# A change to a kernel

A Trainium2 kernel in raw Bass. Each change is traced through the code before it is run; then its result is given, and at the end why.

## The inputs

From the reference program:

~~~python
D_MODEL = 1024
BATCH = 1
SEQ = 512
DEPTH = 1
HEAD_DIM = 64
BRANCH_W = D_MODEL // 4
N_BRANCH = 4
N_HEADS = BRANCH_W // HEAD_DIM
SC_K = 3
SB_BLOCK = 128
SSM_GROUPS = 2
SSM_STATE = 64
SSM_CONV_K = 4
SSM_CHUNK = 256
SSM_CONV_DIM = BRANCH_W + 2 * SSM_GROUPS * SSM_STATE
MOBA_BLOCK = 256
MOBA_TOPK = 3
MOBA_QCHUNK = 128
SEQ_MULTIPLE = 256
FFN_HIDDEN = ((8 * D_MODEL + 3 * 256 - 1) // (3 * 256)) * 256
RMS_EPS = 1e-6
W_A_IN = 3 * BRANCH_W
W_B_IN = 3 * BRANCH_W
W_C_IN = BRANCH_W + SSM_CONV_DIM + N_HEADS
W_D_IN = 3 * BRANCH_W
W_G_IN = N_BRANCH * D_MODEL
IN_SPLITS = [W_A_IN, W_A_IN + W_B_IN, W_A_IN + W_B_IN + W_C_IN,
             W_A_IN + W_B_IN + W_C_IN + W_D_IN]
N_IN = W_A_IN + W_B_IN + W_C_IN + W_D_IN + W_G_IN
CHUNK = 64
EPS = 1e-6
ATT_HEADS = 16
ATT_KV_HEADS = 2
ATT_GROUP = ATT_HEADS // ATT_KV_HEADS
ATT_WIDTH = ATT_HEADS * HEAD_DIM
KV_WIDTH = ATT_KV_HEADS * HEAD_DIM
WINDOW = 128
WINDOW_CHUNKS = WINDOW // CHUNK
ROPE_THETA = 500000.0
def setup_inputs(seed=0):
    out = dict(first_inputs(seed))
    for name, value in second_inputs(seed + 1).items():
        if name != "x":
            out[name + "_2"] = value
    return out
def setup_inputs(seed=0):
    import zlib
    import numpy as np
    out = dict(_drawn_inputs(seed))
    spreads = {}
    factors = {'ssm_conv_b': 4.486,
     'ssm_norm_g': 6.155,
     'norm2_g': 4.616,
     'final_g': 2.75,
     'norm_g_2': 3.039,
     'b_merge_2': 24.563,
     'att_sinks_2': 64.0,
     'sg_b_2': 2.889,
     'sg_ln_g_2': 8.0,
     'sg_ln_b_2': 28.96}
    for name, (base, spread) in spreads.items():
        noise = np.random.default_rng([zlib.crc32(name.encode()), seed]).standard_normal(out[name].shape)
        drawn = base * np.exp(spread * noise) if base else spread * noise
        out[name] = __import__('jax').numpy.asarray(drawn.astype(out[name].dtype))
    for name, factor in factors.items():
        out[name] = (out[name] * factor).astype(out[name].dtype)
    return out
~~~

## The kernel

This version passes the check below. Parts that the changes do not touch are left out, as marked.

~~~python
import numpy as np
import concourse.bass as bass
from concourse import mybir
from contextlib import ExitStack
SEQ, DM = 512, 1024
P = 128
KD = DM // P
TT = SEQ // P
HEADS, DH = 4, 64
BW = HEADS * DH
FFN = 2816
FT = FFN // P
FFN_PARTS = (8, 8, 6)
EPS = 1e-6
NEG = -1e30
UC = 256
# ... lines 17 to 35 left out
RBANK = [(0, 0), (1, 0), (2, 0), (1, 384)]
QREG = [(1152, 128), (896, 256), (512, 384), (0, 512)]
# ... lines 38 to 44 stand in the diff
    AX = mybir.AxisListType
    EXP_LN, EXP_TANH = "natural_log_exp_and_others", "exp_and_others"
    ctx = ExitStack()
    with ctx:
        base = (nc.sbuf_base + 31) // 32 * 32
        def place(name, shape, kb, dt=f32):
            return nc.alloc_sbuf_tensor_at(name, shape, dt, offset=base + int(kb * KB))
        sems = {}
        def sem(name):
            if name not in sems:
                sems[name] = ctx.enter_context(nc.semaphore(name))
            return sems[name]
# ... lines 57 to 67 left out
        sml = place("sml", [P, 256], 113)
        R = place("R", [P, SEQ], 114)
        Z0 = 116.0
# ... lines 71 to 126 left out
        cs2 = place("cs2", [P, 2, SEQ], 48)
# ... lines 128 to 131 left out
        sgh = place("sgh", [P, KD, SEQ], Z0, f32r)
        sgl = place("sgl", [P, KD, SEQ], Z0 + 16, f32r)
# ... lines 134 to 139 stand in the diff
        za = place("za", [P, 4, SEQ], Z0 + 56)
        za_last = place("za_last", [P, 2, SEQ], Z0 + 28)
        k2 = place("k2", [P, 2, SEQ], Z0 + 64)
        v2 = place("v2", [P, TT, GW], Z0 + 68)
        wp = place("wp", [P, 3, 2, 256], Z0 + 70)
# ... lines 145 to 148 left out
        zb = place("zb", [P, 2, SEQ], Z0 + 68)
        sgt = place("sgt", [P, 2, SEQ], Z0 + 72)
# ... lines 151 to 157 stand in the diff
        g4t = place("g4t", [P, 2, SEQ], D0 + 1.5)
# ... lines 159 to 172 left out
        def pcol(name, i, n=1):
            return prm[:, PAR[name][0] + i:PAR[name][0] + i + n]
        ss = sml[:, 0:4]
        rcol = sml[:, 4:8]
# ... lines 177 to 187 left out
        mls = sml[:, 140:144]
        mrl = sml[:, 144:148]
        wmx = sml[:, 148:154]
        wnm = sml[:, 154:160]
        wls = sml[:, 160:166]
        wes = sml[:, 166:172]
        bns = sml[:, 172:220]
# ... lines 195 to 204 stand in the diff
            return ap.bitcast(f32)
        def outer(row):
            return row.rearrange("p (c q) -> p c q", q=P)[:, 0::3, :]
        def halves(bank, row):
            return (outer(row), outer(bank[0:64, :])), (row[:, P:3 * P], bank[64:P, P:3 * P])
        def head_rows(h):
            return slice(64 * (h % 2), 64 * (h % 2) + 64)
# ... lines 212 to 214 left out
        def cols(w, c0, n, k0=0, k=KD):
# ... lines 216 to 227 left out
        n_e0 = _n
        n_qz = n_e0 + 1
        n_vs = n_qz + 8
        n_ga = n_vs + 4
        n_uz = n_ga + 8
        n_gs = n_uz + 8
        n_o2 = n_gs + 8
        N_UNITS = n_o2 + 4
        def tiles_before(n):
            return 2 * n + 2 * min(max(n - n_b0, 0), N_B)
        def raw_count(n):
            def dmas(m):
                return 2 if n_b0 <= m < n_c0 or n_d0 <= m <= n_e0 else 1
            return 16 * sum(dmas(m) for m in range(n % 2, n + 1, 2))
        block = ctx.enter_context(nc.Block())
        @block.sync
        def _(sp):
            sp.dma_start(ident, cst1[:, 0:P]).then_inc(sem("start_in"), 16)
            sp.dma_start(prm[:, :], par).then_inc(sem("start_in"), 16)
# ... lines 247 to 249 left out
            def load(n, src, dst=None):
                sp.dma_start(raw[:, n % 2] if dst is None else dst, src).then_inc(sem(f"raw_in{n % 2}"), 16)
            def slot_free(n):
                if n >= 2:
                    sp.wait_ge(sem("lo_done"), 2 * (n - 1))
            a_cols = (IN_XA, IN_BG, IN_CG, IN_X, IN_BC, IN_Z, IN_QD, IN_KD, IN_VD, IN_QB, IN_KB, IN_VB)
            for n, c in enumerate(a_cols):
                slot_free(n)
                load(n, cols(w_in, c, UC))
                if n == 0:
                    for q in range(4):
                        load_x(q)
                    sp.dma_start(c1[:, P:], cst1[:, P:]).then_inc(sem("c1_in"), 16)
                if n == 1:
                    sp.dma_start(wdt_in[:, :, :], cols(w_in, IN_DT, HEADS)).then_inc(sem("wdt_in"), 16)
            def stream(n0, count, sources):
                with sp.Fori(0, count // 2) as i:
                    for j in range(2):
# ... lines 268 to 271 left out
                        sp.wait_ge(sem("lo_done"), 2 * u + 2 * (n0 - 1))
                        for src, dst in parts:
                            sp.dma_start(dst, src).then_inc(sem(f"raw_in{slot}"), 16)
# ... lines 275 to 278 left out
            for q, br in enumerate(ORDER):
                stream(n_b0 + 4 * q, 4, both(tiles_of(w_in, IN_G + br * DM), tiles_of(w_branch[br], 0, 0, 2, raw_b)))
            stream(n_c0, 4, both(tiles_of(w_o, 0)))
            sp.wait_ge(sem("tile_done"), tiles_before(n_c0))
            sp.dma_start(cs2[:, :, :], cst2a.rearrange("p (a s) -> p a s", a=2)).then_inc(sem("c2_in"), 16)
# ... lines 284 to 290 stand in the diff
                                                  for c, at in ((0, 0), (FFN, P))])
                half = part // 2
                stream(n0 + part, 4, both(tiles_of(w_down, 0, h0, half), tiles_of(w_down, 0, h0 + half, part - half, raw, half)))
            slot_free(n_e0)
            for k in (0, 4):
                load(n_e0, cols(w_in2, I2_K, UC, k, 4), raw[:, n_e0 % 2, k:k + 4])
            sp.wait_ge(sem("tile_done"), tiles_before(n_e0))
            sp.dma_start(sgw[:, :, :], sg_w.rearrange("g i j -> i g j")).then_inc(sem("sgw_in"), 16)
            def stream_pairs(n0, first, second):
                with sp.Fori(0, 4) as p:
                    for j, (w, c0) in enumerate((first, second)):
# ... lines 302 to 304 left out
                        sp.wait_ge(sem("lo_done"), 4 * p + 2 * (n0 + j - 1))
                        sp.dma_start(raw[:, slot], src).then_inc(sem(f"raw_in{slot}"), 16)
# ... lines 307 to 312 left out
            for t in range(TT):
                if t == 1:
                    sp.wait_ge(sem("out_act"), 1)
                else:
                    sp.wait_ge(sem("out_dve"), max(t, 1))
                sp.dma_start(out[t * P:(t + 1) * P, :], ot[:, t, :]).then_inc(sem("o_out"), 16)
            sp.wait_ge(sem("o_out"), 64)
# ... lines 320 to 352 left out
        for st, at in enumerate((24, 33)):
            MIX.setdefault(at, []).append(("swap", st))
# ... lines 355 to 357 left out
        @block.tensor
        def _(pe):
            mm = nc.tensor.matmul
            def gemm_fm(T, n, s, xh, xl, kts, col, first, whi_=whi, wlo_=wlo, hook=None, ready=None, turn=None):
                bank = G[T % 4] if isinstance(T, int) else G[T[1]]
                Tv = T if isinstance(T, int) else T[0]
                if not isinstance(T, int) or T >= 4:
                    pe.wait_ge(sem("tile_free"), Tv - 3)
                else:
                    pe.wait_ge(sem("xg_kept"), T + 1)
                if first:
                    pe.wait_ge(sem("hi_done"), n + 1)
                half = (3 * kts // 2 + 1) // 2
                for k in range(kts):
# ... lines 372 to 377 left out
                    mm(bank[:, :], w, xh[:, k, :], start=(k == 0), stop=False)
                    mm(bank[:, :], w, xl[:, k, :], start=False, stop=False)
                    if hook and k == half - 1:
# ... lines 381 to 383 left out
                for k in range(kts):
                    last = mm(bank[:, :], wlo_[:, s, k, col:col + P], xh[:, k, :], start=False, stop=(k == kts - 1))
                last.then_inc(sem("tile_done"), 1)
            def gemm_tm(T, n, c0, w_cols, per_bank, hook=None):
                bank, s = G[T % 4], n % 2
                pe.wait_ge(sem("tile_free"), T - 3)
                pe.wait_ge(sem("hi_done"), n + 1)
                pe.wait_ge(sem("lo_done"), 2 * n + 2)
                for i in range(per_bank):
                    t = i if per_bank == TT else (T % 2) * per_bank + i
                    o = bank[:, i * w_cols:(i + 1) * w_cols]
                    for k in range(KD):
                        w, tok = slice(c0, c0 + w_cols), slice(t * P, (t + 1) * P)
                        mm(o, hh[:, k, tok], whi[:, s, k, w], start=(k == 0), stop=False)
                        mm(o, hl[:, k, tok], whi[:, s, k, w], start=False, stop=False)
                        last = mm(o, hh[:, k, tok], wlo[:, s, k, w], start=False, stop=(k == KD - 1))
# ... lines 400 to 476 left out
            def st_mn(g):
# ... lines 478 to 480 left out
                mm(M[1][:, :], ones, msq[:, g, :], start=True, stop=True).then_inc(sem("ysum_ps"), 1)
            def st_mo1(h):
                if h == 0:
                    pe.wait_ge(sem("tile_free"), tiles_before(9))
# ... lines 485 to 520 left out
                    pe.wait_ge(sem("tile_free"), tiles_before(12))
# ... lines 522 to 584 left out
            for f, (n0, part, h0) in enumerate(ffn_units):
                if f == 0:
                    gemm_fm(tiles_before(n0), n0, n0 % 2, hh, hl, KD, 0, True, ready=("h2_lo", 0))
                    pe.wait_ge(sem("acc0"), KD)
                    mm(M[0][:, :], ones, acc0[:, :], start=True, stop=True).then_inc(sem("norm_ps"), 1)
# ... lines 590 to 603 left out
            mm(M[1][:, :], ones, acc2[:, :], start=True, stop=True).then_inc(sem("norm_ps"), 1)
# ... lines 605 to 614 left out
            def turn_keys():
                pe.wait_ge(sem("rcol_read"), 1)
                pe.wait_ge(sem("tile_free"), tiles_before(n_e0) + 2)
# ... lines 618 to 623 left out
            def w_scores(s):
                m, c = s // TT, s % TT
                if s % 8 == 0:
# ... lines 627 to 641 stand in the diff
                pe.wait_ge(sem("w_p"), s + 1)
                if s >= 1:
                    pe.wait_ge(sem("w_pt"), s)
                for h in range(2):
                    for kb_ in keys_of(c):
                        last = nc.tensor.transpose(M[2][:, (2 * h + kb_) * P:(2 * h + kb_ + 1) * P],
                                                   wp[:, s % 3, h, kb_ * P:(kb_ + 1) * P], ident)
                last.then_inc(sem("w_t"), 1)
            def w_values(s):
                m, c = s // TT, s % TT
                pe.wait_ge(sem("w_pt"), s + 1)
                if c == 0 and m >= 1:
                    pe.wait_ge(sem("w_o"), m)
                kv = m // 4
# ... lines 656 to 729 left out
        def _(act):
# ... lines 731 to 743 left out
            def link(ins):
                links[0] += 1
                ins.then_inc(sem("act_link"), 1)
                act.wait_ge(sem("act_link"), links[0])
# ... lines 748 to 755 left out
            for m in range(KD):
                act.wait_ge(sem("xT_ps"), m + 1)
                fn(hh[:, m, :], (G + M)[m][:, :], ACT.Copy, scale=pcol("g1", m)).then_inc(sem("h_hi"), 1)
# ... lines 759 to 762 left out
            for t in range(TT):
                if t >= 1:
                    act.wait_ge(sem("ss"), t)
                fn(sqjunk[:, :], xtm[:, t, :], ACT.Square, accum_out=ss[:, t:t + 1]).then_inc(sem("ss"), 1)
            act.wait_ge(sem("ss"), TT)
            rsqrt(rcol, ss, DM).then_inc(sem("rcol"), 1)
            fn(ealog, pcol("alog", 0, 4), ACT.Exp).then_inc(sem("ealog"), 1)
# ... lines 770 to 773 left out
            def st_dtT():
                act.wait_ge(sem("dt_abs"), 1)
                fn(dta, dta, ACT.Exp, scale=-1.0).then_inc(sem("dt_exp"), 1)
# ... lines 777 to 783 left out
            def st_mh1(h):
                act.wait_ge(sem("seg"), h + 1)
                fn(dec[:, :], dec[:, :], ACT.Exp).then_inc(sem("decay"), 1)
# ... lines 787 to 818 left out
            def st_st1(h):
# ... lines 820 to 827 left out
                fn(stl[:, :], stl[:, :], ACT.Exp, scale=-1.0).then_inc(sem("st_exp"), 1)
                act.wait_ge(sem("st_exp"), h + 1)
                fn(stl[:, :], stl[:, :], ACT.Ln, bias=1.0).then_inc(sem("st_ln"), 1)
# ... lines 831 to 835 left out
            def st_st2(h):
                act.wait_ge(sem("st_arg"), h + 1)
                fn(stl[:, :], stl[:, :], ACT.Exp).then_inc(sem("st_we"), 1)
            def st_st3(h):
                out_hi(M[3], "st_o", yh[0], "yb_hi", h)
            def st_swap(st):
                if st == 0:
                    act.wait_ge(sem("yc_lo"), 2)
                    act.wait_ge(sem("tile_free"), tiles_before(8))
                else:
                    act.wait_ge(sem("mo_s"), HEADS)
                    act.wait_ge(sem("tile_free"), tiles_before(11))
                for half, whole in ((qs, (qd, qb)[st]), (ks, (kd, kb)[st])):
                    for to in (0, 64):
                        act.dma_start(half[to:to + 64, :, :], whole[64 - to:P - to, :, :]).then_inc(sem("swapped"), 16)
# ... lines 851 to 867 left out
                            act.wait_ge(sem("tile_free"), tiles_before(5) + i - 3)
# ... lines 869 to 879 left out
            for i in range(N_B):
                n = n_b0 + i
                for j in range(2):
# ... lines 883 to 885 left out
                    act.wait_ge(sem("tile_free"), tiles_before(n) + 2 * j + 1)
                    sigmoid(gt[:, t % 2, :], gt[:, t % 2, :], 0.5).then_inc(sem("gate"), 1)
                    if i // 4 == 3:
                        m = t - 24
                        act.wait_ge(sem("m_sum"), m + 1)
                        fn(mh[:, m, :], merged[:, m, :], ACT.Copy, scale=0.5).then_inc(sem("m_hi"), 1)
                    run_mix(stages, 24 + t)
            for p in range(4):
                for j in range(2):
# ... lines 895 to 897 left out
                    act.wait_ge(sem("tile_free"), tiles_before(n_c0) + m + 1)
# ... lines 899 to 901 left out
                    fn(hh[:, m, :], xT[:, m, :], ACT.Copy, scale=pcol("g2", m)).then_inc(sem("h2_hi"), 1)
            act.preload_act_table_set(EXP_LN)
            act.wait_ge(sem("norm_ps"), 1)
            rsqrt(R[:, :], M[0][:, :], DM).then_inc(sem("R2"), 1)
            for f, (n0, part, h0) in enumerate(ffn_units):
# ... lines 907 to 910 left out
                        act.wait_ge(sem("tile_free"), 4 * i + tiles_before(n) + 1)
# ... lines 912 to 917 left out
                for m in range(KD):
# ... lines 919 to 921 left out
                    act.wait_ge(sem("tile_free"), tiles_before(n) + m % 2 + 1)
# ... lines 923 to 925 left out
                    fn(sq2[:, m % 2, :], xT[:, m, :], ACT.Square, scale=pcol("fg", m)).then_inc(sem("sq12"), 1)
                    fn(hh[:, m, :], xT[:, m, :], ACT.Copy, scale=fgng[:, m:m + 1]).then_inc(sem("h3_hi"), 1)
# ... lines 928 to 931 left out
            fn(r2[:, :], r1[:, :], ACT.Exp, scale=-1.0).then_inc(sem("r1_sq"), 1)
            act.wait_ge(sem("r1_sq"), 1)
            fn(r1[:, :], r1[:, :], ACT.Exp, scale=-0.5).then_inc(sem("r1"), 1)
            act.wait_ge(sem("n3_var"), 1)
            rsqrt(r2[:, :], r2[:, :], DM).then_inc(sem("r2"), 1)
            act.preload_act_table_set(EXP_TANH)
# ... lines 938 to 949 stand in the diff
                    act.wait_ge(sem("w_v"), s - 1)
# ... lines 951 to 956 left out
            def w_out(s):
                if s % TT == TT - 1:
                    m = s // TT
                    act.wait_ge(sem("w_o"), m + 1)
                    fn(ath[:, m, :], att_t[:, :], ACT.Copy).then_inc(sem("at_hi"), 1)
            def w_slot(limit):
# ... lines 963 to 967 left out
                if 0 <= i - 3 < STEPS:
                    w_turned(i - 3)
                if i < STEPS:
                    w_exp(i)
                pos[0] += 1
            def swap_halves(tiles, T):
# ... lines 974 to 981 stand in the diff
                    act.wait_ge(sem("za"), m - 1)
                sigmoid(za_e[:, m % 2, :], za_tile(m)).then_inc(sem("za_e"), 1)
            swap_halves(1, tiles_before(n_e0) + 1)
            for p in range(4):
                n = n_qz + 2 * p
                lim = W_PER * p
                for u in range(2):
                    for j in range(2):
                        w_slot(lim)
                        if j == 0:
                            if u == 1:
                                swap_halves(2, tiles_before(n) + 2)
                            split(n + u + 1)
                            w_slot(lim)
                        if u == 1 and j == 1:
                            attention_gate(2 * p)
# ... lines 998 to 1008 left out
            for t in range(TT):
                act.wait_ge(sem("tile_free"), tiles_before(n_vs + 4))
                fn(vg[:, t, :], vg[:, t, :], ACT.Gelu).then_inc(sem("vs_act"), 1)
            act.wait_ge(sem("ln_var"), 1)
            fn(lrs, lrs, ACT.Sqrt).then_inc(sem("ln_rs"), 1)
            def gates(n0, buf, i0, bias0):
                for p in range(4):
                    for u in range(2):
                        if n0 != n_ga or p + u > 0:
                            split(n0 + 2 * p + u + 1)
                        if u == 0:
                            for j in range(2):
                                m = 2 * p + j
                                act.wait_ge(sem("tile_free"), tiles_before(n0 + 2 * p) + j + 1)
                                fn(buf[:, j, :], buf[:, j, :], ACT.Sigmoid, bias=pcol("bm", bias0 + m)).then_inc(sem("gm_act"), 1)
# ... lines 1024 to 1033 left out
                    act.wait_ge(sem("tile_free"), tiles_before(n) + j + 1)
# ... lines 1035 to 1037 left out
                    act.wait_ge(sem("tile_free"), tiles_before(n + 1) + j + 1)
# ... lines 1039 to 1053 left out
                    act.wait_ge(sem("tile_free"), tiles_before(n_o2) + m + 1)
# ... lines 1055 to 1061 left out
            rsqrt(rcol, M[0][:, 0:TT], DM).then_inc(sem("R4"), 1)
            act.wait_ge(sem("R4"), 1)
            act.wait_ge(sem("o_copied"), KD)
            fn(ot[:, 1, :], ot[:, 1, :], ACT.Copy, scale=rcol[:, 1:2]).then_inc(sem("out_act"), 1)
        @block.vector
        def _(dve):
            v = nc.vector
            tt, ts, stt = v.tensor_tensor, v.tensor_scalar, v.scalar_tensor_tensor
            links = [0]
            def link(ins):
                links[0] += 1
                ins.then_inc(sem("dve_link"), 1)
                dve.wait_ge(sem("dve_link"), links[0])
            def tile_ready(T):
                dve.wait_ge(sem("tile_done"), T + 1)
            def scaled(T, dst, scale=None):
                tile_ready(T)
                if scale is None:
                    ins = tt(dst, G[T % 4][:, :], R[:, :], ALU.mult)
                else:
                    ins = stt(out=dst, in0=G[T % 4][:, :], scalar=scale, in1=R[:, :], op0=ALU.mult, op1=ALU.mult)
                ins.then_inc(sem("tile_free"), 1)
                dve.wait_ge(sem("tile_free"), T + 1)
            def scaled_tm(T, dsts, w):
                tile_ready(T)
                for i, (t, dst) in enumerate(dsts):
                    last = ts(dst, G[T % 4][:, i * w:(i + 1) * w], rcol[:, t:t + 1], None, ALU.mult)
                last.then_inc(sem("tile_free"), 1)
            dve.wait_ge(sem("start_in"), 32)
            for m in range(KD):
# ... lines 1092 to 1094 left out
                for g in {0: (0,), KD - 1: (1, 2, 3)}.get(m, ()):
                    v.tensor_copy(xT[:, g, :], G[g][:, :]).then_inc(sem("xg_kept"), 1)
            ts(half_c, pcol("cw", 0, 20), 0.5, None, ALU.mult)
            tt(fgng, pcol("fg", 0, 8), pcol("ng2", 0, 8), ALU.mult)
            dve.wait_ge(sem("rcol"), 1)
# ... lines 1100 to 1118 left out
            def silu_out(i, dst, val):
                dve.wait_ge(sem("sig"), i + 1)
                stt(out=dst, in0=etmp[:, :], scalar=1.0, in1=val, op0=ALU.add, op1=ALU.mult).then_inc(sem("silu"), 1)
# ... lines 1122 to 1130 left out
            def st_dt():
                dve.wait_ge(sem("dt_ps"), 1)
                tt(dtf[:, :], M[0][:, :], R[:, :], ALU.mult).then_inc(sem("dt_f"), 1)
            def st_dtT():
# ... lines 1135 to 1154 left out
                stt(out=adt.rearrange("p (t h) -> p t h", h=HEADS), in0=dtv.rearrange("p (t h) -> p t h", h=HEADS), scalar=-1.0,
                    in1=ealog.unsqueeze(1).broadcast_to((P, TT, HEADS)), op0=ALU.mult, op1=ALU.mult).then_inc(sem("adt"), 1)
            def spread(h):
# ... lines 1158 to 1161 left out
                wide = a.broadcast_to((P, TT, P))
                link(v.tensor_copy(adtb[:, :, :], wide))
                tt(adtb_l[:, :, :], wide, as_f32(adtb[:, :, :]), ALU.subtract).then_inc(sem("adtb"), 1)
# ... lines 1165 to 1214 left out
            def st_mo1(h):
# ... lines 1216 to 1227 left out
                ts(mnm, mmx, -1.0, None, ALU.mult).then_inc(sem("mo_nm"), 1)
# ... lines 1229 to 1303 left out
            for i in range(N_B):
                n, br = n_b0 + i, i // 4
                for j in range(2):
# ... lines 1307 to 1309 left out
                    tt(g, G[T % 4][:, :], R[:, :], ALU.mult).then_inc(sem("tile_free"), 1)
# ... lines 1311 to 1314 left out
                            .then_inc(sem("tile_free"), 1)
                    else:
                        stt(out=g, in0=g, scalar=1.0, in1=G[(T + 1) % 4][:, :], op0=ALU.add, op1=ALU.mult)\
                            .then_inc(sem("tile_free"), 1)
                        dve.wait_ge(sem("tile_free"), T + 2)
# ... lines 1320 to 1329 left out
            def accumulate(acc, sq, m, name):
                if m == 0:
                    v.tensor_copy(acc[:, :], sq[:, 0, :]).then_inc(sem(name), 1)
                else:
                    dve.wait_ge(sem(name), m)
                    tt(acc[:, :], acc[:, :], sq[:, m % 2, :], ALU.add).then_inc(sem(name), 1)
            def add_residual(T, m):
                tile_ready(T)
                tt(xT[:, m, :], xT[:, m, :], G[T % 4][:, :], ALU.add).then_inc(sem("tile_free"), 1)
# ... lines 1339 to 1346 left out
            def hidden_pair(i, n0, h0, before):
                for j in range(2):
# ... lines 1349 to 1352 left out
                    tt(fg_t[:, s, :], G[T % 4][:, :], R[:, :], ALU.mult).then_inc(sem("tile_free"), 1)
                    dve.wait_ge(sem("tile_done"), 4 * i + T + 2)
                    tt(fu_t[:, s, :], G[(T + 1) % 4][:, :], R[:, :], ALU.mult).then_inc(sem("tile_free"), 1)
                    dve.wait_ge(sem("tile_free"), 4 * i + T + 2)
                    dve.wait_ge(sem("gate_act"), 2 * i + h0 + j + 1)
                    tt(fu_t[:, s, :], fu_t[:, s, :], fg_t[:, s, :], ALU.mult).then_inc(sem("dve_link"), 1)
                    dve.wait_ge(sem("dve_link"), 4 * i + before + 2 * j + 1)
                    ts(flat(ah), fu_t[:, s, :], 1.0, None, ALU.mult).then_inc(sem("dve_link"), 1)
                    dve.wait_ge(sem("dve_link"), 4 * i + before + 2 * j + 2)
                    tt(flat(al), fu_t[:, s, :], as_f32(flat(ah)), ALU.subtract).then_inc(sem("act_lo"), 1)
            for f, (n0, part, h0) in enumerate(ffn_units):
# ... lines 1364 to 1367 left out
                if f < len(FFN_PARTS) - 1:
                    with dve.Fori(0, 2) as i:
                        for q in range(4):
                            tile = xT[:, bass.ds(4 * i + q, 1), :].rearrange("p a s -> p (a s)")
                            dve.wait_ge(sem("tile_done"), 4 * i + T0 + q + 1)
                            tt(tile, tile, G[(T0 + q) % 4][:, :], ALU.add).then_inc(sem("tile_free"), 1)
                    dve.wait_ge(sem("tile_free"), T0 + KD)
# ... lines 1375 to 1384 left out
            link(v.memset(rope_t[:, :, :], 0.0))
            dve.wait_ge(sem("r1_sq"), 1)
            tt(r2[:, :], M[1][:, :], r2[:, :], ALU.mult).then_inc(sem("n3_var"), 1)
            dve.wait_ge(sem("r1"), 1)
# ... lines 1389 to 1398 stand in the diff
                last = stt(out=xT[:, m, :], in0=xT[:, m, :], scalar=pcol("fg", m), in1=r1[:, :], op0=ALU.mult, op1=ALU.mult)
            link(last)
            dve.wait_ge(sem("rcol_ps"), 1)
            v.tensor_copy(rcol, M[2][:, :].rearrange("p (t c) -> p t c", t=TT)[:, :, 0]).then_inc(sem("rcol_read"), 1)
            dve.wait_ge(sem("wT_ps"), 1)
            for b in range(2):
                last = v.tensor_copy(wT[:, 4 * b:4 * b + 4, :].rearrange("p g i -> p (g i)"), M[b][:, :])
# ... lines 1406 to 1451 stand in the diff
                    m = s // TT
                    dve.wait_ge(sem("w_v"), s + 1)
                    tt(att_t[:, :], M[3][:, :], za_tile(m), ALU.mult).then_inc(sem("w_o"), 1)
# ... lines 1455 to 1459 left out
            def w_slot(limit):
# ... lines 1461 to 1474 stand in the diff
                    dve.wait_ge(sem("za_e"), m + 1)
                    stt(out=za_tile(m), in0=za_e[:, m % 2, :], scalar=1.0, in1=za_tile(m), op0=ALU.add, op1=ALU.mult)\
                        .then_inc(sem("za"), 1)
                dve.wait_ge(sem("za"), 2 * p + 2)
            for p in range(4):
                n = n_qz + 2 * p
                lim = W_PER * p
                for u in range(2):
                    for j in range(2):
                        m, T = 2 * p + j, tiles_before(n + u) + j
                        w_slot(lim)
# ... lines 1486 to 1492 stand in the diff
                        tile_ready(T)
# ... lines 1494 to 1501 stand in the diff
                            gate_attention(p - 1)
            for p in range(4):
                n = n_vs + p
                for j in range(2):
                    T = tiles_before(n) + j
                    w_slot(STEPS)
                    w_slot(STEPS)
                    tile_ready(T)
                    for i in range(2):
                        t = (T % 2) * 2 + i
                        last = ts(vg[:, t, p * UC:(p + 1) * UC], G[T % 4][:, i * UC:(i + 1) * UC], rcol[:, t:t + 1], None, ALU.mult)
                    last.then_inc(sem("tile_free"), 1)
                    dve.wait_ge(sem("tile_free"), T + 1)
                    if p == 0 and j == 1:
                        gate_attention(3)
            while pos[0] < STEPS + 5:
                w_slot(STEPS)
            def layer_norm_stats():
# ... lines 1520 to 1528 left out
                v.reciprocal(lrs, lrs).then_inc(sem("ln_var"), 1)
                dve.wait_ge(sem("ln_rs"), 1)
            def layer_norm(t):
                link(ts(vg[:, t, :], vg[:, t, :], mv[:, 2 * t:2 * t + 1], lrs[:, t:t + 1], ALU.subtract, ALU.mult))
                link(tt(vg[:, t, :], vg[:, t, :], lng[:, :], ALU.mult))
                tt(vg[:, t, :], vg[:, t, :], lnb[:, :], ALU.add).then_inc(sem("vb_ready"), 1)
            def gates(n0, buf, second):
                for p in range(4):
# ... lines 1537 to 1543 left out
                    for j in range(2):
# ... lines 1545 to 1547 left out
                        if not second:
                            tt(y2[:, m, :], G[T % 4][:, :], buf[:, j, :], ALU.mult).then_inc(sem("tile_free"), 1)
                            dve.wait_ge(sem("tile_free"), T + 1)
                        else:
                            tt(buf[:, j, :], G[T % 4][:, :], buf[:, j, :], ALU.mult).then_inc(sem("tile_free"), 1)
                            dve.wait_ge(sem("tile_free"), T + 1)
                            tt(y2[:, m, :], y2[:, m, :], buf[:, j, :], ALU.add).then_inc(sem("y2_sum"), 1)
# ... lines 1555 to 1557 left out
            for p in range(4):
# ... lines 1559 to 1563 left out
                for j in range(2):
# ... lines 1565 to 1567 left out
                    ins = tt(d.rearrange("p (t i) -> p t i", t=TT), M[m % 2][:, :].rearrange("p (t i) -> p t i", t=TT),
                             bsb[:, m, :].unsqueeze(1).broadcast_to((P, TT, P)), ALU.add)
                    ins.then_inc(sem("mixed"), 1)
# ... lines 1571 to 1578 left out
            for m in range(KD):
                T = tiles_before(n_o2) + m
                add_residual(T, m)
                dve.wait_ge(sem("tile_free"), T + 1)
                if m >= 2:
                    dve.wait_ge(sem("o_ps"), m - 1)
                ts(fo[:, m % 2, :], xT[:, m, :], pcol("fg2", m), None, ALU.mult).then_inc(sem("fo"), 1)
# ... lines 1586 to 1589 left out
            for t in (0, 2, 3):
                ts(ot[:, t, :], ot[:, t, :], rcol[:, t:t + 1], None, ALU.mult).then_inc(sem("out_dve"), 1)
def constants():
    i = np.arange(P)
    f = np.float32
    upper = np.concatenate([(i[:, None] <= i[None, :]).astype(f), np.ones((P, 3 * P), f)], 1)
    cst1 = np.concatenate([np.eye(P, dtype=f), upper, (i[:, None] < i[None, :]).astype(f),
                           (i[:, None] > i[None, :]).astype(f),
                           np.where(i[None, :] > i[:, None], f(NEG), f(0)).astype(f)], 1)
    half = 8
    inv = f(500000.0) ** (-(np.arange(half, dtype=f) * f(2.0)) / f(16))
# ... lines 1601 to 1616 stand in the diff
    import concourse.bacc as bacc
    from concourse.bass_utils import run_bass_kernel_spmd
    col = lambda a: np.asarray(a).reshape(-1, P).T
    row = lambda a: np.broadcast_to(np.asarray(a).reshape(1, -1), (P, np.asarray(a).size))
    par = np.ascontiguousarray(np.concatenate([
        col(norm1_g), col(conv_a_w), col(ssm_conv_w), col(ssm_conv_b), col(ssm_norm_g),
# ... lines 1623 to 1632 stand in the diff
    }
    arrays = {k: np.ascontiguousarray(v) for k, v in arrays.items()}
    nc = bacc.Bacc("TRN2", target_bir_lowering=False, num_devices=1)
    ins = [nc.dram_tensor(k, v.shape, mybir.dt.from_np(v.dtype), kind="ExternalInput").ap() for k, v in arrays.items()]
    out = nc.dram_tensor("out", (SEQ, DM), mybir.dt.float32, kind="ExternalOutput").ap()
    build_program(nc, *ins, out)
    r = run_bass_kernel_spmd(nc, [arrays], core_ids=[0])
    return np.asarray(r.results[0]["out"]).reshape(1, SEQ, DM)
~~~

## The check

Each version is built for the chip and then run in the instruction-level simulator with its race detector on. The run must end, and the outputs must be finite and agree with the reference within bounds. A version can fail by a data race, a semaphore race, a deadlock, NaN or inf, wrong values, a read of memory that it has not written, or a refusal by the build. The simulator fills memory that was never written with NaN and refuses most reads of bytes that still belong to an earlier tile. The race detector takes semaphore waits and drains, with what follows from them, as order. Queue order serves between TensorE's matmuls and transposes, except in the row-tile case below; on another engine it does not order a compute instruction's write after an earlier compute instruction's read, whatever the distance. It also counts as data races, when nothing orders them, two engines on one PSUM bank and 32-partition quadrant, reads included; two matmuls from different row tiles of one tiling mode into one bank and quadrant; and two Pool instructions in which different Q7 cores both read or both write the same 16 partitions, the cores being counted from each operand's start partition. A wait on an engine's compute instruction covers its earlier compute instructions. Most reads of SBUF or PSUM bytes last written under another tensor's name are refused, padding included.

## Change 1, to the kernel above

~~~diff
--- before.py
+++ after.py
@@ -38,7 +38,7 @@
 QBANK = [(1, 384), (2, 0), (1, 0), (0, 0)]
 BANKS = [(0, 512, 0), (1, 512, 512), (2, 256, 0)]
 RUNS = [(0, 0, 0, 512), (1, 0, 512, 384), (2, 0, 896, 256), (1, 384, 1152, 128)]
-def build_program(nc, x, par, cst1, cst2a, cst2b, w_in, w_branch, w_o, w_gu, w_down, w_in2, sg_w, sg_b, ln_g,
+def build_program(nc, x, par, cst1, cst2a, w_in, w_branch, w_o, w_gu, w_down, w_in2, sg_w, sg_b, ln_g,
                   ln_b, w_ao, w_so, w_o2, out):
     f32, f32r = mybir.dt.float32, mybir.dt.float32r
     ALU, ACT = mybir.AluOpType, mybir.ActivationFunctionType
@@ -134,6 +134,7 @@
         vg = place("vg", [P, TT, DM], Z0 + 32)
         rope_q = place("rope_q", [P, 2, SEQ], Z0 + 32)
         rope_t = place("rope_t", [P, 2, SEQ], Z0 + 36)
+        rope_s = place("rope_s", [P, 2, SEQ], Z0 + 40)
         za_e = place("za_e", [P, 2, SEQ], Z0 + 12)
         y2 = place("y2", [P, KD, SEQ], Z0 + 48)
         q2 = place("q2", [P, 4, SEQ], Z0 + 48)
@@ -151,7 +152,6 @@
         y2h = place("y2h", [P, KD, SEQ], Z0 + 32, f32r)
         y2l = place("y2l", [P, KD, SEQ], Z0 + 64, f32r)
         D0 = Z0 + 82.25
-        perm = place("perm", [P, P + 256], D0)
         bsb = place("bsb", [P, 8, P], D0 + 1.5)
         wT = place("wT", [P, 8, P], D0 + 5.5)
         sgw = place("sgw", [P, 8, P], Z0 + 70)
@@ -195,10 +195,18 @@
         mv = sml[:, 220:228]
         lrs = sml[:, 228:232]
         half_c = sml[:, 232:252]
+        less_sink = sml[:, 132:148]
         one_of_32 = sml[:, 252:256]
         G = [ctx.enter_context(nc.psum_tensor(f"gemm{i}", [P, 512], f32)) for i in range(4)]
-        M = [ctx.enter_context(nc.psum_tensor(f"mix{i}", [P, 512], f32)) for i in range(4)]
+        mix01 = ctx.enter_context(nc.psum_tensor("mix01", [P, 1024], f32))
+        M = [mix01[:, 0:512], mix01[:, 512:1024]] + [ctx.enter_context(nc.psum_tensor(f"mix{i}", [P, 512], f32)) for i in (2, 3)]
         STEPS, W_PER = KD * TT, 6
+        def w_bank(s):
+            return mix01[:, :].rearrange("p (h c) -> p h c", h=2)[:, :, 256 * (s % 2):256 * (s % 2) + 192]
+        def w_cols(s, i):
+            return mix01[:, 464 + 16 * (s % 2) + 4 * i:464 + 16 * (s % 2) + 4 * i + 2]
+        def w_from(s):
+            return 64 if s % TT == 0 else 0
         def za_tile(m):
             return za[:, m % 4, :] if m < 6 else za_last[:, m - 6, :]
         def as_f32(ap):
@@ -284,7 +292,6 @@
             sp.dma_start(lng[:, :], ln_g.partition_broadcast(P)).then_inc(sem("c2_in"), 16)
             sp.dma_start(lnb[:, :], ln_b.partition_broadcast(P)).then_inc(sem("c2_in"), 16)
             sp.wait_ge(sem("m_lo"), KD)
-            sp.dma_start(perm[:, :], cst2b).then_inc(sem("c2_in"), 16)
             sp.dma_start(bsb[:, :, :].rearrange("p g i -> p (g i)"), sg_b.partition_broadcast(P)).then_inc(sem("c2_in"), 16)
             for n0, part, h0 in ffn_units:
                 stream(n0, part, lambda u, slot: [(cols(w_gu, (u + h0) * P + c, P), raw[:, slot, :, at:at + P])
@@ -627,15 +634,17 @@
                     pe.wait_ge(sem("q_ready"), s // 8 + 1)
                 if s == 0:
                     pe.wait_ge(sem("k_ready"), 1)
-                if s >= 1:
-                    pe.wait_ge(sem("w_s"), s)
+                if s >= 2:
+                    pe.wait_ge(sem("w_p"), s - 1)
                 kv = m // 4
-                for h in range(2):
-                    r = slice(64 * h, 64 * h + 64)
-                    k0 = max(c - 1, 0) * P
-                    o = P if c == 0 else 0
-                    last = mm(M[h][:, o:256], q2[r, m % 4, c * P:(c + 1) * P], k2[r, kv, k0:(c + 1) * P],
-                              start=True, stop=True)
+                for i in range(2):
+                    n = 2 * c + i
+                    k0 = max(n - 2, 0)
+                    lo = 64 * (k0 + 2 - n)
+                    for h in range(2):
+                        r = slice(64 * h, 64 * h + 64)
+                        last = mm(w_bank(s)[64 * i:64 * i + 64, h, lo:192], q2[r, m % 4, n * 64:n * 64 + 64],
+                                  k2[r, kv, k0 * 64:n * 64 + 64], start=True, stop=True)
                 last.then_inc(sem("w_ps"), 1)
             def w_turn(s):
                 m, c = s // TT, s % TT
@@ -938,12 +947,13 @@
             pos = [0]
             def w_exp(s):
                 act.wait_ge(sem("w_nm"), s + 1)
-                b = 2 * (s % 3)
-                c0 = P if s % TT == 0 else 0
+                b, m = 2 * (s % 3), s // TT
                 for h in range(2):
-                    fn(wp[:, s % 3, h, c0:256], wp[:, s % 3, h, c0:256], ACT.Exp, bias=wnm[:, b + h:b + h + 1],
-                       accum_out=wls[:, b + h:b + h + 1])
-                fn(wes[:, b:b + 2], wes[:, b:b + 2], ACT.Exp).then_inc(sem("w_e"), 1)
+                    p = w_bank(s)[:, h, w_from(s):]
+                    fn(p, p, ACT.Exp, bias=wnm[:, b + h:b + h + 1], accum_out=wls[:, b + h:b + h + 1])
+                for h in range(2):
+                    last = fn(w_cols(s, 1)[:, h:h + 1], pcol("sink", 2 * m + h), ACT.Exp, bias=wnm[:, b + h:b + h + 1])
+                last.then_inc(sem("w_e"), 1)
             def w_turned(s):
                 act.wait_ge(sem("w_t"), s + 1)
                 if s >= 2:
@@ -974,8 +984,12 @@
                 act.wait_ge(sem("tile_free"), T)
                 for r in (0, 64):
                     for a, b in ((0, 8), (8, 0)):
-                        act.dma_start(rope_t[r + a:r + a + 8, 0:tiles, :], rope_q[r + b:r + b + 8, 0:tiles, :])\
-                            .then_inc(sem("rope_in"), 16)
+                        if tiles == 2:
+                            act.dma_start(rope_t[r + a:r + a + 8, :, :], rope_s[r + b:r + b + 8, :, :]).then_inc(sem("rope_in"), 16)
+                        else:
+                            for kv in range(2):
+                                act.dma_start(rope_t[r + a:r + a + 8, kv, :], rope_s[64 * kv + b:64 * kv + b + 8, 0, :])\
+                                    .then_inc(sem("rope_in"), 16)
             def attention_gate(m):
                 act.wait_ge(sem("tile_free"), tiles_before(n_qz + m // 2 * 2 + 1) + m % 2 + 1)
                 if m >= 2:
@@ -1389,10 +1403,19 @@
             dve.wait_ge(sem("r2"), 1)
             tt(R[:, :], r1[:, :], r2[:, :], ALU.mult).then_inc(sem("R3"), 1)
             T = tiles_before(n_e0)
-            dve.wait_ge(sem("c2_in"), 80)
+            dve.wait_ge(sem("c2_in"), 64)
             tile_ready(T)
             dve.wait_ge(sem("R3"), 1)
-            tt(rope_q[:, 0, :], G[T % 4][:, :], R[:, :], ALU.mult).then_inc(sem("tile_free"), 1)
+            for i in range(2):
+                last = tt(cs2[:, i, :], cs2[:, i, :], R[:, :], ALU.mult)
+            link(last)
+            stt(out=rope_s[:, 0, :], in0=G[T % 4][:, :], scalar=DH ** -0.5, in1=cs2[:, 1, :], op0=ALU.mult, op1=ALU.mult)
+            for kv in range(2):
+                for half in range(2):
+                    r = slice(64 * kv, 64 * kv + 64)
+                    last = stt(out=k2[64 * half:64 * half + 64, kv, :], in0=G[T % 4][r, :], scalar=DH ** -0.5, in1=cs2[r, 0, :],
+                               op0=ALU.mult, op1=ALU.mult)
+            last.then_inc(sem("tile_free"), 1)
             tile_ready(T + 1)
             tt(wpt[:, 0, :], G[(T + 1) % 4][:, :], R[:, :], ALU.mult).then_inc(sem("tile_free"), 1)
             for m in range(KD):
@@ -1406,46 +1429,37 @@
             last.then_inc(sem("wT_read"), 1)
             dve.wait_ge(sem("wT_read"), 1)
             v.memset(wT[64:P, :, 0:64], 0.0).then_inc(sem("wT_ready"), 1)
-            def rope(i, tiles):
-                dve.wait_ge(sem("rope_in"), 64 * (i + 1))
-                wide = lambda a: cs2[:, a, :].unsqueeze(1).broadcast_to((P, tiles, SEQ))
-                tt(rope_t[:, 0:tiles, :], rope_t[:, 0:tiles, :], wide(1), ALU.mult)
-                link(tt(rope_q[:, 0:tiles, :], rope_q[:, 0:tiles, :], wide(0), ALU.mult))
+            v.memset(wp[0:64, :, :, 192:256], 0.0)
+            v.memset(wp[64:P, :, :, 0:64], 0.0)
+            link(ts(less_sink, pcol("sink", 0, 16), -1.0, None, ALU.mult))
             def finish_keys():
-                rope(0, 1)
-                for kv in range(2):
-                    for half in range(2):
-                        r = slice(64 * kv, 64 * kv + 64)
-                        last = tt(k2[64 * half:64 * half + 64, kv, :], rope_q[r, 0, :], rope_t[r, 0, :], ALU.add)
+                dve.wait_ge(sem("rope_in"), 128)
+                dve.wait_ge(sem("tile_free"), tiles_before(n_e0) + 1)
+                tt(k2[:, :, :], k2[:, :, :], rope_t[:, :, :], ALU.add)
                 dve.wait_ge(sem("v2_ps"), 1)
                 last = v.tensor_copy(v2[:, :, :].rearrange("p t c -> p (t c)"), M[2][:, :])
                 last.then_inc(sem("k_ready"), 1)
                 dve.wait_ge(sem("k_ready"), 1)
             pos = [0]
-            mask = perm[:, P:P + 256]
             def w_soft(s):
-                m, c = s // TT, s % TT
-                b, sl = 2 * (s % 3), s % 3
-                c0 = P if c == 0 else 0
+                b, m = 2 * (s % 3), s // TT
+                if s % TT == 0:
+                    link(v.memset(w_bank(s)[0:64, :, 64:P], NEG))
                 dve.wait_ge(sem("w_ps"), s + 1)
+                link(v.reduce_max(w_cols(s, 0), w_bank(s)[:, :, w_from(s):], AX.X))
+                stt(out=wnm[:, b:b + 2], in0=w_cols(s, 0), scalar=-1.0, in1=less_sink[:, 2 * m:2 * m + 2],
+                    op0=ALU.mult, op1=ALU.min).then_inc(sem("w_nm"), 1)
+            def w_norm(s):
+                b, sl, lo = 2 * (s % 3), s % 3, w_from(s)
+                dve.wait_ge(sem("w_e"), s + 1)
+                link(tt(w_cols(s, 2), w_cols(s, 1), wls[:, b:b + 2], ALU.add))
+                link(v.reciprocal(wls[:, b:b + 2], w_cols(s, 2)))
                 if s >= 3:
                     dve.wait_ge(sem("w_t"), s - 2)
-                for h in range(2):
-                    last = tt(wp[:, sl, h, c0:256], M[h][:, c0:256], mask[:, c0:256], ALU.add)
-                last.then_inc(sem("w_s"), 1)
-                dve.wait_ge(sem("w_s"), s + 1)
-                link(v.reduce_max(wmx[:, b:b + 2], wp[:, sl, :, c0:256], AX.X))
-                link(tt(wmx[:, b:b + 2], wmx[:, b:b + 2], pcol("sink", 2 * m, 2), ALU.max))
-                link(ts(wnm[:, b:b + 2], wmx[:, b:b + 2], -1.0, None, ALU.mult))
-                tt(wes[:, b:b + 2], wnm[:, b:b + 2], pcol("sink", 2 * m, 2), ALU.add).then_inc(sem("w_nm"), 1)
-            def w_norm(s):
-                b, sl = 2 * (s % 3), s % 3
-                c0 = P if s % TT == 0 else 0
-                dve.wait_ge(sem("w_e"), s + 1)
-                link(tt(wls[:, b:b + 2], wls[:, b:b + 2], wes[:, b:b + 2], ALU.add))
-                link(v.reciprocal(wls[:, b:b + 2], wls[:, b:b + 2]))
-                for h in range(2):
-                    last = ts(wp[:, sl, h, c0:256], wp[:, sl, h, c0:256], wls[:, b + h:b + h + 1], None, ALU.mult)
+                for i in range(2):
+                    r = slice(64 * i, 64 * i + 64)
+                    last = tt(wp[r, sl, :, 64 * i + lo:64 * i + 192], w_bank(s)[r, :, lo:],
+                              wls[r, b:b + 2].unsqueeze(2).broadcast_to((64, 2, 192 - lo)), ALU.mult)
                 last.then_inc(sem("w_p"), 1)
             def w_out(s):
                 if s % TT == TT - 1:
@@ -1461,14 +1475,14 @@
                 i = pos[0]
                 if i >= limit and limit < STEPS:
                     return
+                if i < STEPS:
+                    w_soft(i)
                 if 0 <= i - 1 < STEPS:
                     w_norm(i - 1)
                 if 0 <= i - 5 < STEPS:
                     w_rest(i - 5)
                 if 0 <= i - 4 < STEPS:
                     w_out(i - 4)
-                if i < STEPS:
-                    w_soft(i)
                 pos[0] += 1
             def gate_attention(p):
                 for m in (2 * p, 2 * p + 1):
@@ -1486,7 +1500,7 @@
                         if j == 0:
                             w_slot(lim)
                         if u == 1 and j == 0:
-                            rope(1 + p, 2)
+                            dve.wait_ge(sem("rope_in"), 128 + 64 * (p + 1))
                             b = 2 * p % 4
                             tt(q2[:, b:b + 2, :], rope_q[:, :, :], rope_t[:, :, :], ALU.add).then_inc(sem("q_ready"), 1)
                             dve.wait_ge(sem("q_ready"), p + 1)
@@ -1494,8 +1508,8 @@
                         if u == 0:
                             if p == 0 and j == 0:
                                 finish_keys()
-                            stt(out=rope_q[:, j, :], in0=G[T % 4][:, :], scalar=DH ** -0.5, in1=R[:, :], op0=ALU.mult, op1=ALU.mult)\
-                                .then_inc(sem("tile_free"), 1)
+                            tt(rope_s[:, j, :], G[T % 4][:, :], cs2[:, 1, :], ALU.mult)
+                            tt(rope_q[:, j, :], G[T % 4][:, :], cs2[:, 0, :], ALU.mult).then_inc(sem("tile_free"), 1)
                         else:
                             scaled(T, za_tile(m), 0.5)
                         if p >= 1 and u == 0 and j == 1:
@@ -1601,16 +1615,9 @@
     ang = np.arange(SEQ, dtype=f)[None, :] * inv[:, None].astype(f)
     cos, sin = np.ones((64, SEQ), f), np.zeros((64, SEQ), f)
     cos[0:8] = cos[8:16] = np.cos(ang)
-    sin[0:8], sin[8:16] = -np.sin(ang), np.sin(ang)
-    swap = np.zeros((P, P), f)
-    for h in range(2):
-        for d in range(half):
-            swap[64 * h + d + half, 64 * h + d] = swap[64 * h + d, 64 * h + d + half] = 1
-    win = np.zeros((P, 256), f)
-    win[0:64, 192:256] = NEG
-    win[64:128, 0:64] = NEG
+    sin[0:8], sin[8:16] = np.sin(ang), -np.sin(ang)
     cst2a = np.concatenate([np.tile(cos, (2, 1)), np.tile(sin, (2, 1))], 1)
-    return cst1, cst2a, np.concatenate([swap, win], 1)
+    return cst1, cst2a
 def kernel(x, norm1_g, w_in, conv_a_w, ssm_conv_w, ssm_conv_b, ssm_dt_bias, ssm_a_log, ssm_d, ssm_norm_g, w_branch,
            w_o, norm2_g, w_gate_up, w_down, final_g, norm_g_2, w_in_2, b_merge_2, att_sinks_2, sg_w_2, sg_b_2,
            sg_ln_g_2, sg_ln_b_2, w_att_out_2, w_sg_out_2, w_o_2, final_g_2):
@@ -1623,10 +1630,10 @@
         np.repeat(np.asarray(ssm_d).reshape(2, 2).T, 64, axis=0), col(norm2_g), col(final_g), col(norm_g_2), col(b_merge_2),
         col(final_g_2), row(att_sinks_2), row(ssm_dt_bias), row(ssm_a_log),
         np.full((P, 1), EPS, np.float32)], axis=1))
-    cst1, cst2a, cst2b = constants()
+    cst1, cst2a = constants()
     a = np.asarray
     arrays = {
-        "x": a(x)[0], "par": par, "cst1": cst1, "cst2a": cst2a, "cst2b": cst2b, "w_in": a(w_in)[0], "w_branch": a(w_branch)[0],
+        "x": a(x)[0], "par": par, "cst1": cst1, "cst2a": cst2a, "w_in": a(w_in)[0], "w_branch": a(w_branch)[0],
         "w_o": a(w_o)[0], "w_gu": a(w_gate_up)[0], "w_down": a(w_down)[0], "w_in2": a(w_in_2)[0], "sg_w": a(sg_w_2)[0],
         "sg_b": a(sg_b_2).reshape(-1), "ln_g": a(sg_ln_g_2).reshape(-1), "ln_b": a(sg_ln_b_2).reshape(-1),
         "w_ao": a(w_att_out_2)[0], "w_so": a(w_sg_out_2)[0], "w_o2": a(w_o_2)[0],
~~~

### Trace

1. The hunks, in order.
- `cst2b` and `perm` go, with one `c2_in` DMA. `rope_s` is new at Z0+40.
- `less_sink = sml[:, 132:148]` is new. `mix01` [P,1024] holds M[0] and M[1]. `w_bank`, `w_cols` and `w_from` are new.
- `w_scores` waits `w_p >= s-1` in place of `w_s`, and issues four matmuls, 64 partitions by up to 192 columns.
- `w_exp` runs Exp in place in PSUM; the sink Exp goes to `w_cols(s,1)`.
- `swap_halves` reads `rope_s`, with 8 DMAs for keys and 4 for queries.
- DVE waits `c2_in` 64, scales `cs2` by `R`, and writes `rope_s` and `k2` from G.
- `rope` goes; `wp` margins are zeroed; `finish_keys`, `w_soft` and `w_norm` are rewritten.
- `w_slot` runs `w_soft(i)` before `w_norm(i-1)`.
- `rope_in` waits become 128+64(p+1). The signs of `sin` flip.

2. `c2_in`. The DMAs were `cs2`, `lng`, `lnb`, `perm` and `bsb`: 80. Four remain: 64, the full count. The wait matches.

3. `rope_in`. `swap_halves(1, ...)` issues 2·2·2 = 8 DMAs, 128. Each `swap_halves(2, ...)` issues 4, 64, so the totals are 192, 256, 320, 384, equal to `128 + 64 * (p + 1)`. Can the query DMAs help meet the 128? They wait `tile_free >= tiles_before(n) + 2`, which DVE raises only after `finish_keys` has passed `rope_in >= 128`. The count is unambiguous.

4. `rope_s` and `k2`. The write of `rope_s[:, 0, :]` precedes the `last` that raises `tile_free`, and ACT waits `tiles_before(n_e0) + 1`; that wait covers the earlier instruction. The overwrite at p=0, j=0 follows `finish_keys`, so the key DMAs are complete. At p=1 it follows `rope_in >= 192`. `finish_keys` waits `tile_free` before reading `k2`. `rope_t` rows outside the swapped ones come from `v.memset(rope_t[:, :, :], 0.0)` and are no longer multiplied. With the flipped signs, row d+8 of `rope_s` is −sin·x[d+8] and lands in row d, which is the old product. The `k2` instruction has one PSUM input and one SBUF input. Rope is sound as printed.

5. PSUM layout. `w_bank(s)[:, h, :]` is columns 512h + 256(s%2) to +192. Head 0 is always bank 0 of `mix01` and head 1 bank 1, for both parities.
- s=0: columns 0:192 and 512:704.
- s=1: columns 256:448 and 768:960.
- `w_cols(0, i)`: 464, 468, 472. `w_cols(1, i)`: 480, 484, 488. All lie in bank 0, on 128 partitions.

The columns are disjoint, yet even and odd steps share both banks and all four quadrants. The Trainium skill, page "PSUM — Partial Sum Buffer", states that two engines on one bank and quadrant collide even at disjoint columns, reads included. The check counts that as a data race. Every pair of neighbouring steps therefore needs an order between engines.

6. Are the row tiles apart? h=0 uses rows 0:64 and writes bank 0; h=1 uses rows 64:128 and writes bank 1. The two values of i are column tiles of one row tile. No two row tiles meet in a bank.

7. Step s=0 by hand. n=0: k0=0, lo=128, output partitions 0:64, columns 128:192. n=1: k0=0, lo=64, partitions 64:128, columns 64:192. Widths match the key slices, 64 and 128. The gap, partitions 0:64 and columns 64:128, is filled by `link(v.memset(w_bank(s)[0:64, :, 64:P], NEG))`. This memset stands before `dve.wait_ge(sem("w_ps"), s + 1)`. On PE, `w_scores(0)` waits `q_ready >= 1` and `k_ready >= 1`. With `lim = 0` at p=0 every `w_slot` returns at once. DVE raises `q_ready` at p=0, u=1, j=0 and reaches `w_soft(0)` only at p=1. So PE's waits are met by instructions before the memset, and no semaphore that PE waits on in `w_scores(0)` follows it. DVE writes quadrants 0 and 1 of both banks while PE may write the same quadrants at columns 128:192. The PE schedule between GEMM tiles is left out, and a `tile_free` or `tile_done` wait there could order this pair.

8. Step s=1. `if s >= 2: pe.wait_ge(sem("w_p"), s - 1)` gives no wait at s=1. The old code waited `w_s >= 1` here, that is, for DVE's read of M[h]. That wait goes with the removed block. PE writes columns 256:448 of both banks while `reduce_max(w_cols(0, 0), w_bank(0)...)` on DVE and the in-place Exp of step 0 on ACT use the same banks. `w_scores(1)` holds nothing that orders them.

9. ACT against DVE, from printed lines alone. DVE's slot 0 runs `w_soft(0)` and raises `w_nm` to 1. ACT's `w_exp(0)` waits `w_nm >= 1`, then reads and writes `w_bank(0)` and writes `w_cols(0, 1)`. DVE's slot 1 now starts with `w_soft(1)`: it waits `w_ps >= 2`, then reads `w_bank(1)` and writes `w_cols(1, 0)` at columns 480:482 of bank 0. Its wait `w_e >= 1` comes only afterwards, in `w_norm(0)`. Does `w_ps >= 2` carry ACT's completion? `w_scores(1)` does not wait on `w_e` or `w_p`, by step 8. At p=1, u=0, j=0 DVE runs slots 0 and 1 back to back, `w_slot(lim)` twice, with no tile wait between them. The reduce on DVE and the Exp on ACT are unordered on bank 0 and bank 1. In the old order `w_norm(i-1)` came first and ACT touched no PSUM here.

10. A middle trip, s=5. PE waits `w_p >= 4`, the end of `w_norm(3)`. DVE's slot 5 is `w_soft(5)` then `w_norm(4)`. `w_soft(5)` needs `w_ps >= 6`, so the matmuls of step 5 come after `w_norm(3)` and before `w_norm(4)`, the interval in which `w_exp(4)` runs on the same banks. After `w_nm >= 6`, `w_exp(5)` on ACT also overlaps `w_norm(4)`, which reads `w_bank(4)` and writes `w_cols(4, 2)`. The last trip, s=31, waits `w_p >= 30` and overlaps step 30 alike.

11. Deadlock? PE step s needs `w_norm(s-2)`, run in DVE slot s−1, which needs `w_ps >= s` and `w_e >= s-1`. Both come from earlier steps, so the chain advances.

12. Remaining places. `less_sink` overlaps `mls` and `mrl` inside `sml`, the same tensor, written under `link` before its first read. `min(-max, -sink)` equals the old negated maximum. `tt(w_cols(s, 2), w_cols(s, 1), wls...)` has one PSUM input, fp32. `wp` lies at Z0+70, as does `sgw`; the new memsets follow `wT_ps >= 1`, whose PE side is left out. For c=0 the block 128:256 of `wp` is filled by 128:192 plus the zero margin for i=0, and by 128:256 for i=1. A reduce across two banks in one instruction is allowed on trn2 by the Trainium skill, page "Advanced Engine Details and Errata".

13. Weighing. Counts, shapes and values hold in steps 2 to 4, 6 and 12. The bank sharing of step 5 leaves engine pairs unordered: possibly memset against matmul at s=0, and on every schedule ACT's `w_exp(0)` against DVE's `w_soft(1)`, repeated each step. A refusal by the build of a new operand would come earlier, but no printed line shows one. The forecast is a PSUM bank conflict on `mix01`, reported as a data race.

Verdict before the run: it fails with a data race (chance of passing: 4 in 100).

### Result

The version failed with a data race.

~~~text
PsumBankConflict: PSUM bank conflict (core 0): DVE WRITE(mix01) and the earlier PE WRITE(mix01) both use PSUM bank 4, partitions 0-31, and nothing orders them: the earlier instruction is PE instruction #3928 and engine DVE is only synchronized with PE instructions through #3915.
Prior Instruction I-4756 :  PE Matmult wait:S[k_ready]>=1 out=[dt.float32@mix01_set+128:[[1024, 64], [1, 64]]] in=[dt.float32@k2_134_set:[[1024, 64], [1, 64]], dt.float32@q2_131_set:[[2048, 64], [1, 64]]] start_tensor_calc=True stop_tensor_calc=True tile_size=(64, 64) tile_position=(0, 0) 
Current Instruction I-9778 : DVE Memset wait:S[tile_free]>=170 out=[dt.float32@mix01_set+64:[[1024, 64], [512, 2], [1, 64]]] mode=Const constant=4048155338  update:S[dve_link]++1
~~~

## Trying a fix

Step 7 found it: Memset I-9778 (`mix01` +64) meets PE #3928, I-4756 (+128), beyond DVE's #3915. Steps 8 to 10 name the same slip. This repair orders all users per step: memset after `w_ps`, scores after `w_norm(s-1)`, hence `w_norm` before `w_soft`.

~~~diff
--- before.py
+++ after.py
@@ -635,6 +635,6 @@
                 if s == 0:
                     pe.wait_ge(sem("k_ready"), 1)
-                if s >= 2:
-                    pe.wait_ge(sem("w_p"), s - 1)
+                if s >= 1:
+                    pe.wait_ge(sem("w_p"), s)
                 kv = m // 4
                 for i in range(2):
@@ -1444,7 +1444,7 @@
             def w_soft(s):
                 b, m = 2 * (s % 3), s // TT
+                dve.wait_ge(sem("w_ps"), s + 1)
                 if s % TT == 0:
                     link(v.memset(w_bank(s)[0:64, :, 64:P], NEG))
-                dve.wait_ge(sem("w_ps"), s + 1)
                 link(v.reduce_max(w_cols(s, 0), w_bank(s)[:, :, w_from(s):], AX.X))
                 stt(out=wnm[:, b:b + 2], in0=w_cols(s, 0), scalar=-1.0, in1=less_sink[:, 2 * m:2 * m + 2],
@@ -1476,6 +1476,4 @@
                 if i >= limit and limit < STEPS:
                     return
-                if i < STEPS:
-                    w_soft(i)
                 if 0 <= i - 1 < STEPS:
                     w_norm(i - 1)
@@ -1484,4 +1482,6 @@
                 if 0 <= i - 4 < STEPS:
                     w_out(i - 4)
+                if i < STEPS:
+                    w_soft(i)
                 pos[0] += 1
             def gate_attention(p):
~~~

Each step becomes one chain on both banks: scores, `w_ps`, memset and maximum, `w_nm`, Exp, `w_e`, `w_norm`, `w_p`, next scores. The memset leaves the matmuls' columns alone. The new risk is deadlock: PE step s now needs DVE's slot s, and PE's slot placement is left out, though #3928 likely lies in the hook of the tile that DVE's slot precedes. A hidden fault in the new PSUM operands or `rope_s` remains possible. Passing is more likely than not. Chance of passing: 71 in 100.

The patched version passed the check.

The run confirms the order in the simulator; the patched version was not run on a chip. The patch cures the fault, and no hunk was tested alone. It gives up the overlap of neighbouring steps and the new slot order, so the alternating columns buy no concurrency. Steps 8 to 10 do not name the same slip: they concern neighbouring steps, while both instructions of the reported pair belong to step 0. The memset does share columns 64:128 with the matmuls of `i = 1`, but those write partitions 64:128, so no element is overwritten. The forecast guessed at PE's left-out slot placement; the run ended without deadlock.

## Why change 1 failed

The deciding rule comes from the message and from the Trainium skill, "PSUM — Partial Sum Buffer": two engines on one bank and quadrant must be ordered, even at different addresses. The old kernel had no such memset; it added `mask` after the `w_ps` wait and wrote SBUF.

On a chip an overlap in time raises `PSUM_COLLISION` and mostly drops the VectorE write, so the `NEG` fill could be lost (not run).

The trace in hindsight. Step 7 decided it: it named the memset above the `w_ps` wait and the matmul's output partitions and columns.

Step 7 left open whether a `tile_free` or `tile_done` wait in the left-out PE schedule orders the pair; the message settles that none does. Step 13 marked this pair "possibly" and leaned on `w_exp(0)` against `w_soft(1)`, which comes later and was not reported; its words "on every schedule" rest on PE lines that are left out. It also filed the pair under step 5's sharing between even and odd steps, though the pair needs only the misplaced wait.

Step 12 rested on left-out lines for the `wp` memsets over `sgw`; the patched version keeps those memsets and passed.

To carry over. When a change adds an access to a PSUM bank, such as a VectorE fill of unused columns, check that a wait or a drain orders it against every access by another engine to the same bank and quadrant, reads included, whatever the columns. When pipeline steps alternate inside PSUM, check that accesses of different engines from neighbouring steps fall in different banks or quadrants, or are ordered.
